# A change to a kernel

A Trainium2 kernel in raw Bass. Each change is traced through the code before it is run; then its result is given, and at the end why.

## The inputs

From the reference program:

~~~python
D_MODEL = 1024
BATCH = 1
SEQ = 256
DEPTH = 1
PLE_DIM = 256
D_FF = 2816
N_HEADS = 8
N_KV_HEADS = 2
HEAD_DIM = 64
HEADS_PER_GROUP = N_HEADS // N_KV_HEADS
NSA_WIDTH = N_HEADS * HEAD_DIM
KV_WIDTH = N_KV_HEADS * HEAD_DIM
S5_WIDTH = D_MODEL - NSA_WIDTH
S5_GROUP = 16
S5_GROUPS = S5_WIDTH // S5_GROUP
S5_STATE = 64
CMP_LEN = 32
CMP_STRIDE = 16
CMP_HIDDEN = 256
SEL_BLOCK = 64
SEL_TOPK = 16
WINDOW = 512
Q_BLOCK = 128
ROPE_THETA = 10000.0
RMS_EPS = 1e-6
NEG = -1e30
BIG = 1e9
IN_COLS = NSA_WIDTH + 6 * KV_WIDTH + 3 * N_HEADS + S5_WIDTH
DEPTH_2 = 2
CTX_LEN = 256
GRID_W = 64
N_BRANCH = 3
BRANCH_W = D_MODEL // 2
RET_HEADS = 4
RET_DK = BRANCH_W // RET_HEADS
DIFF_HEADS = 4
DIFF_DV = BRANCH_W // DIFF_HEADS
DIFF_DQK = DIFF_DV // 2
MLP_GROUPS = 4
MLP_GW = BRANCH_W // MLP_GROUPS
CHUNK = 128
RET_CHUNK = 128
ROPE_BASE = 10000.0
EPS = 1e-6
KV_SIZES = (BRANCH_W, BRANCH_W, BRANCH_W, BRANCH_W)
REST_SIZES = (BRANCH_W,) * 7 + (N_BRANCH * D_MODEL,)
def setup_inputs(seed=0):
    out = dict(first_inputs(seed))
    for name, value in second_inputs(seed + 1).items():
        if name != "x":
            out[name + "_2"] = value
    return out
def setup_inputs(seed=0):
    import zlib
    import numpy as np
    out = dict(_drawn_inputs(seed))
    spreads = {}
    factors = {'norm_mix': 3.14,
     'cmp_pe_k': 8.0,
     'cmp_pe_v': 2.784,
     's5_a_re': 8.0,
     's5_a_im': 2.718,
     's5_log_dt': 2.754,
     's5_b_re': 3.87,
     's5_b_im': 3.838,
     's5_c_re': 3.842,
     's5_c_im': 3.794,
     's5_b_glu': 8.0,
     'norm_ffn2': 2.827,
     'norm_ple': 6.127,
     'g_post_2': 2.675,
     'diff_lambda_q_2': 4.123,
     'diff_lambda_k_2': 8.0}
    for name, (base, spread) in spreads.items():
        noise = np.random.default_rng([zlib.crc32(name.encode()), seed]).standard_normal(out[name].shape)
        drawn = base * np.exp(spread * noise) if base else spread * noise
        out[name] = jnp.asarray(drawn.astype(out[name].dtype))
    for name, factor in factors.items():
        out[name] = (out[name] * factor).astype(out[name].dtype)
    return out
~~~

## The kernel

This version passes the check below. Parts that the changes do not touch are left out, as marked.

~~~python
from contextlib import ExitStack
import numpy as np
import concourse.bass as bass
from concourse import mybir
ACT = mybir.ActivationFunctionType
ALU = mybir.AluOpType
AX_X = mybir.AxisListType.X
F32 = mybir.dt.float32
F32R = mybir.dt.float32r
I32 = mybir.dt.int32
BF16 = mybir.dt.bfloat16
P = 128
AREA = 25472
D = 1024
KT = D // P
T = 256
# ... lines 17 to 22 left out
HEADS, HD = 8, 64
# ... lines 24 to 26 left out
CH = 4
NC = T // CH
# ... lines 29 to 52 left out
def stream_plan():
# ... lines 54 to 60 left out
    names.extend([("u", j) for j in range(4)] + [("kc",), ("vc",)])
# ... lines 62 to 67 left out
    names.extend([("plew", c) for c in range(2)] + [("pleg", j) for j in range(KT)])
# ... lines 69 to 77 left out
SPLIT_KINDS = ("ffn1", "ffn2", "u", "kc", "vc", "q", "ks", "kw", "vg", "pleg", "dk", "dq", "dv", "dg",
               "rk", "rq", "rv", "rg", "mv", "mu", "mg", "mlog", "wbo", "wo", "wout")
UNIT_WIDTH = lambda name: BW if name[0] == "wbo" and name[3] == 1 else UW
SPLIT_UNITS = [name for name in UNITS if name[0] in SPLIT_KINDS]
SPLIT = {name: n for n, name in enumerate(SPLIT_UNITS)}
FU = 3 * FT
LOW = {}
for _name in SPLIT_UNITS:
    _who = "pool" if _name[0] in ("wout", "pleg") else "dve"
    LOW[_name] = (_who, 1 + sum(1 for w, _ in LOW.values() if w == _who))
PACK = [
    ("g_ffn1", 8), ("g_mix", 8), ("g_ffn2", 8), ("g_ple", 8), ("g_final", 8), ("g_pre", 16), ("g_post", 16),
    ("b_mod", 48), ("pT", 512), ("ident", 128), ("ones", 128), ("rot64", 128), ("steps", 256),
]
PACK1 = [
    ("a_re", 16), ("a_im", 16), ("log_dt", 16), ("s5_d", 4), ("b_glu", 4), ("b_re", 512),
    ("b_im", 512), ("c_re", 512), ("c_im", 512), ("pe", 32), ("w2k", 128), ("w2v", 128),
    ("cos1", 256), ("sin1", 256), ("causal", 128), ("cmask", 32), ("cneg", 32), ("gmask", 2),
]
PACK2 = [
    ("lamq", 256), ("lamk", 256), ("ret_logit", 16), ("wsT", 1024), ("rot128", 128),
    ("cosr", 256), ("sinr", 256), ("cosd", 256), ("sind", 256), ("dist", 512), ("jrow", 4),
]
width = lambda parts: sum(n for _, n in parts)
OFF = {}
for _parts, _base in ((PACK, 0), (PACK1, width(PACK)), (PACK2, width(PACK))):
    for _k, (_name, _n) in enumerate(_parts):
# ... lines 105 to 111 stand in the diff
    + [(("cmpk",), "act"), (("cmpv",), "act"), (("s5y", 3), "dve"), (("turn",), "act"), (("kcmp",), "act"), (("vcmp",), "dve")]
    + [(("glu", j), "act") for j in range(4)]
    + [(("cscore",), "dve"), (("cprob",), "act")]
)
BANK_USES += [(None, None)] * (-len(BANK_USES) % 4)
BANK_USES += [(("wout", j), "dve") for j in range(KT)]
BANK_USES += [(("plew", _j), "act") for _j in range(4)] + [(("pleg", _j), "act") for _j in range(KT)]
for _l in range(LAYERS):
    for _n, _part in enumerate(HEAD_PARTS[_l] + SLOT_PARTS[_l]):
        _tiles, _who = (4 if _l == 0 else 2, "dve") if _part == "mv" else (4, "act")
        for _j in range(4):
            if _j < _tiles:
                BANK_USES += [((_part, _l, _j), _who)]
            _rope = RING_ROPES[_l].get(4 * (_n - len(HEAD_PARTS[_l])) + _j)
            if _rope:
                BANK_USES += [(("rope", _rope, _l, half), "dve") for half in range(2)]
    for _f in range(KT):
        BANK_USES += [(("mlog", _l, _b, _f), "act") for _b in range(3)]
        BANK_USES += [(("wbo", _l, _b, _f), "dve") for _b in range(3)]
    BANK_USES += [(("wo", _l, j), "act") for j in range(KT)]
    if _l == 0:
        BANK_USES += [(("woc", _l, j), "act") for j in range(LATE_HALF, KT)]
BANK = {}
_taken = {"act": 0, "dve": 0}
# ... lines 136 to 139 left out
    BANK[_name] = (_n % 4, _n, _eng, _taken[_eng])
NORMED = [0, 8, 16, 24]
# ... lines 142 to 168 left out
def two_block_kernel(nc, stream, mod_stream, cond, pack, pack2, bs_rows, x_in, ctx_in, out):
    with ExitStack() as es:
# ... lines 171 to 210 left out
        area = sb("area", [P, AREA])
# ... lines 212 to 241 left out
        cpow = cut(NST, 2, CH * 32)
        uT = cut(4, CH, NC)
        flat_u = area[:, Area.at - T * 4:Area.at]
        scan_decay = cut(NST, NC)
        lag = cut(CH - 1, 4, P)
        s5v = cut(24, NST)
        at_bT = Area.at
        bT = cut(CH, 2, 4 * P)
# ... lines 250 to 262 left out
        pwp = area[:, at_tables:at_tables + KT * T].rearrange("p (a b) -> p a b", a=KT)
# ... lines 264 to 304 left out
        def bank(b, a=0, n=512):
            return ps[:, 512 * b + a:512 * b + a + n]
# ... lines 307 to 313 left out
        act_evac = sem("act_evac")
# ... lines 315 to 322 left out
        normed_ready = sem("normed_ready")
# ... lines 324 to 330 left out
        S = {}
        def s(name):
            if name not in S:
                S[name] = sem(name)
            return S[name]
        EV = {"act": act_evac, "dve": dve_evac}
        def wait_taken(eng, name):
            _, _, who, count = BANK[name]
            eng.wait_ge(EV[who], count)
# ... lines 340 to 392 left out
        def _(pe):
            def unit(name, rounds=0):
# ... lines 395 to 408 left out
            all_p, all_t = slice(0, P), slice(0, T)
            def sumsq(n, tokens=T, at=0, b=7, tiles=range(KT)):
                for k in tiles:
                    pe.wait_ge(squares_ready, KT * n + k + 1)
                    src = (sq if n < 6 else sq2)[:, k, at:at + tokens]
                    m = pe.matmul(bank(b, 0, tokens), c("ones"), src, start=(k == 0), stop=(k == KT - 1), skip_group_check=True)
                    if k == KT - 1:
                        m.then_inc(sumsq_ready, 1)
            def ffn(tag, n_norm, n_ffn):
                sumsq(n_norm, T)
                def first_up():
                    wts = [split_unit((tag, w, 0)) for w in ("w1", "w3")]
                    for k in range(KT):
                        pe.wait_ge(normed_ready, NORMED[n_norm] + k + 1)
                        for half in range(2):
                            m = exact(bank(4, T * half, T), wts[half], (all_p, slice(P * k, P * k + P)),
                                      hn, (all_p, k, slice(0, T)), k == 0 and half == 0, k == KT - 1)
                            if k == KT - 1:
                                m.then_inc(units_multiplied, 1)
                def up(f, body=0):
                    for half, w in enumerate(("w1", "w3")):
                        wt = split_unit((tag, w, f), body)
                        for k in range(KT):
                            m = exact(bank(4 + f % 4, T * half, T), wt, (all_p, slice(P * k, P * k + P)),
                                      hn, (all_p, k, slice(0, T)), k == 0 and half == 0, k == KT - 1)
                        m.then_inc(units_multiplied, 1)
                def down(f, body=0, hidden=0):
                    wt = split_unit((tag, "w2", f), body)
                    pe.wait_ge(hidden_ready, FT * n_ffn + f + 1 + hidden)
                    for j in range(KT):
                        m = exact(bank(j // 2, T * (j % 2), T), wt, (all_p, slice(P * j, P * j + P)),
# ... lines 440 to 450 left out
            ffn("ffn1", 0, 0)
            sumsq(1, T)
            def project_pair(names, tokens, sem_, counts):
                wts = [split_unit(name) for name in names]
                for name in names:
                    bank_free(pe, name)
                for k in range(KT):
                    pe.wait_ge(sem_, counts[k])
                    for name, wt in zip(names, wts):
                        m = exact(bank(BANK[name][0], 0, tokens), wt, (all_p, slice(P * k, P * k + P)),
                                  hn, (all_p, k, slice(0, tokens)), k == 0, k == KT - 1)
                        if k == KT - 1:
                            m.then_inc(units_multiplied, 1)
            def project(name, tokens=T, cols=None, kt=KT, src=None):
                split = name in SPLIT
                wt = split_unit(name) if split else unit(name)
                bank_free(pe, name)
                b = BANK[name][0]
                for k in range(kt):
                    if split:
                        m = exact(bank(b, 0, tokens), wt, (all_p, slice(P * k, P * k + P)), hn, (all_p, k, slice(0, tokens)),
                                  k == 0, k == kt - 1)
                    else:
# ... lines 474 to 480 stand in the diff
                if k >= 2:
                    pe.wait_ge(s("bt_copied"), k - 1)
                for part in range(2):
                    for j in range(4):
                        m = pe.transpose(bank(4 + 2 * (k % 2) + part, P * j, P), bpow[k][:, part, P * j:P * j + P], c("ident"))
                m.then_inc(s("bt_turned"), 1)
            def lags():
                bank_free(pe, ("lags",))
                b = BANK["lags",][0]
                for j in range(4):
                    for part in range(2):
                        for r in range(4):
                            i = 4 * j + r
                            m = pe.matmul(ps[32 * r:32 * r + 32, 512 * b + 96 * j:512 * b + 96 * j + 96],
                                          bpow[0][:, part, 32 * i:32 * i + 32], cpow[:, i, part, 0:96],
                                          start=(part == 0), stop=(part == 1), skip_group_check=True)
                m.then_inc(s("lags_made"), 1)
            def s5_in(j):
                if j == 0:
                    pe.wait_ge(s("bt_copied"), 4)
                else:
                    pe.wait_ge(s("s5_prod"), j)
                wait_taken(pe, ("u", j))
                for part in range(2):
                    for q in range(CH):
                        for r in range(4):
                            rows = slice(32 * r, 32 * r + 32)
                            o = bank(4 + r, NC * part, NC)
                            w = bT[rows, q, part, P * j:P * j + P]
                            if q == 0:
                                m = pe.matmul(o, w, uT[rows, j, 0, :], start=True, stop=False, skip_group_check=True)
                            else:
                                m = pe.matmul(o[:, 1:NC], w, uT[rows, j, CH - q, 0:NC - 1], start=False, stop=(q == CH - 1),
                                              skip_group_check=True)
                m.then_inc(s("s5_bu"), 1)
            def s5_out(j):
                bank_free(pe, ("s5y", j))
                if j == 0:
                    wait_taken(pe, ("lags",))
# ... lines 520 to 522 left out
                for t in range(CH):
                    for part in range(2):
                        for r in range(4):
                            pe.matmul(ps[32 * r:32 * r + 32, 512 * b + NC * t:512 * b + NC * t + NC],
                                      cpow[:, 4 * j + r, part, 32 * t:32 * t + 32], x[:, part, r, :],
                                      start=(t == 0 and part == 0), stop=(t == 0 and part == 1), skip_group_check=True)
                for t in range(1, CH):
                    for q in range(1, t + 1):
                        m = pe.matmul(bank(b, NC * t, NC), lag[:, t - q, j, :], uT[:, j, q, :], start=False, stop=(q == t),
                                      skip_group_check=True)
                m.then_inc(s("s5_y"), 1)
            rotations = [[6], [0, 1], [2, 3], [4, 5]]
            turned_tiles = [("kc",), ("q", 1), ("q", 3), ("kw",)]
            def rotate(n):
                bank_free(pe, ("rot", n))
                wait_taken(pe, turned_tiles[n])
                for h_, z in enumerate(rotations[n]):
                    m = pe.matmul(bank(BANK["rot", n][0], T * h_, T), c("rot64"), zq[:, z, :], start=(h_ == 0), stop=True,
                                  skip_group_check=True)
                m.then_inc(s("rotated"), 1)
            def project_gates(cc_):
                wt = split_unit(("vg", cc_))
                for tt in range(2):
                    if cc_ == 0:
                        bank_free(pe, ("vg", tt))
                    for k in range(3 * cc_, min(3 * cc_ + 3, KT)):
                        m = exact(bank(BANK["vg", tt][0], 0, 280), wt, (all_p, slice(280 * (k - 3 * cc_), 280 * (k - 3 * cc_) + 280)),
# ... lines 550 to 555 stand in the diff
            turn_input(2)
# ... lines 557 to 563 stand in the diff
            project(("q", 1))
            project(("q", 2))
            rotate(1)
            project(("q", 3))
            project(("ks",))
            s5_out(0)
            s5_in(1)
            project(("kw",))
            rotate(2)
            project_gates(0)
            rotate(3)
            project_gates(1)
            s5_out(1)
            s5_in(2)
            project_gates(2)
            s5_out(2)
            s5_in(3)
            for cc_ in range(4):
                wts = [unit((tag, cc_)) for tag in ("cmpk", "cmpv")]
                if cc_ == 0:
                    pe.wait_ge(s("blk_ready"), 2)
                    for tag in ("cmpk", "cmpv"):
                        bank_free(pe, (tag,))
                for lp in range(4 * cc_, 4 * cc_ + 4):
# ... lines 588 to 594 left out
            def scores(p):
# ... lines 596 to 603 left out
                rows = [slice(HD * g, HD * g + HD) for g in range(2)]
                o = [bank(4 + 2 * (p % 2) + g) for g in range(2)]
                for g in range(2):
                    pe.matmul(o[g][:, 0:P], zq[rows[g], j, 0:P], zq[rows[g], 4 + br, 0:P], start=True, stop=False, skip_group_check=True)
                for g in range(2):
                    pe.matmul(o[g][:, P:3 * P], zq[rows[g], j, P:2 * P], zq[rows[g], 4 + br, 0:2 * P],
# ... lines 610 to 659 left out
            for cc_ in range(2):
                wt = unit(("glu", cc_))
                for j in (2 * cc_, 2 * cc_ + 1):
# ... lines 663 to 690 left out
            wts = [split_unit(("wout", j)) for j in range(2)]
            for n, k in enumerate((4, 5, 6, 7, 0, 1, 2, 3)):
                if k >= 4:
                    pe.wait_ge(s("s5_low"), k - 3)
                else:
                    pe.wait_ge(s("o_taken"), k + 1)
                for j in range(2):
                    m = exact(bank(BANK["wout", j][0], 0, T), wts[j], (all_p, slice(P * k, P * k + P)),
                              hn, (all_p, k, slice(0, T)), n == 0, n == KT - 1)
                    if n == KT - 1:
                        m.then_inc(units_multiplied, 1)
            for j in range(2, KT):
                wt = split_unit(("wout", j))
                bank_free(pe, ("wout", j))
                for k in range(KT):
                    m = exact(bank(BANK["wout", j][0], 0, T), wt, (all_p, slice(P * k, P * k + P)),
                              hn, (all_p, k, slice(0, T)), k == 0, k == KT - 1)
                m.then_inc(units_multiplied, 1)
            ffn("ffn2", 2, 1)
            sumsq(3, T, T, 6)
            for cc_ in range(2):
                wt = unit(("plew", cc_))
                for j in range(4):
                    if j % 2 == 0:
# ... lines 715 to 726 stand in the diff
                if j >= 3:
                    sumsq(5, 2 * T, tiles=[j - 3])
            def context_half(name):
                wt = split_unit(name)
                bank_free(pe, name)
                pe.wait_ge(s("ctx_modulated"), KT)
                for k in range(KT):
                    exact(bank(BANK[name][0], T, T), wt, (all_p, slice(P * k, P * k + P)),
                          hn, (all_p, k, slice(T, 2 * T)), k == 0, k == KT - 1)
            def residual_halves(names):
                wts = [w_parts(name) for name in names]
                for k in range(KT):
                    pe.wait_ge(s("modulated"), k + 1)
                    for name, wt in zip(names, wts):
                        m = exact(bank(BANK[name][0], 0, T), wt, (all_p, slice(P * k, P * k + P)),
                                  hn, (all_p, k, slice(0, T)), False, k == KT - 1)
                        if k == KT - 1:
                            m.then_inc(units_multiplied, 1)
            context_half(("dk", 0, 0))
            sumsq(5, 2 * T, tiles=range(KT - 3, KT))
            pe.wait_ge(block2_loaded, 32)
            context_half(("dk", 0, 1))
            def project2(name, l, tokens, ctx_by_tile=False):
                wt = split_unit(name)
                bank_free(pe, name)
                o = bank(BANK[name][0], 0, tokens)
                for k in range(KT):
                    if ctx_by_tile:
                        pe.wait_ge(s("ctx_modulated"), KT * l + k + 1)
                    m = exact(o, wt, (all_p, slice(P * k, P * k + P)), hn, (all_p, k, slice(0, tokens)), k == 0, k == KT - 1)
                    if k == (3 if tokens > T else 5):
                        head_sum()
                m.then_inc(units_multiplied, 1)
            def project_values(part, l, cc_, tiles):
                wt = split_unit((part, l, cc_))
                for tt in range(tiles):
                    if cc_ == 0:
                        bank_free(pe, (part, l, tt))
                    for k in range(2):
                        m = exact(bank(BANK[part, l, tt][0]), wt, (all_p, slice(BW * k, BW * k + BW)),
                                  hn, (all_p, 2 * cc_ + k, slice(P * tt, P * tt + P)), cc_ == 0 and k == 0, cc_ == 3 and k == 1,
                                  x_stationary=True)
                    if part == "mv" and cc_ == 3 and tt < tiles - 1:
# ... lines 770 to 793 left out
            def diff(l, step):
                nd = len(DIFF[l])
                if step < nd:
# ... lines 797 to 801 left out
                    for m_ in range(2):
                        rows = slice(HD * m_, HD * m_ + HD)
                        keys = slice(T * st, 2 * T)
                        q0 = T * st + P * qt
                        pe.matmul(bank(4 + m_, T * st, 2 * T - T * st), diffz[rows, 4 + hh, q0:q0 + P], diffz[rows, hh, keys],
# ... lines 807 to 889 left out
            for l in range(LAYERS):
# ... lines 891 to 899 left out
                else:
                    for j in range(LATE_HALF, KT - 1):
                        merged_context(j)
                    sumsq(7, b=5)
                    merged_context(KT - 1)
                    project_pair([("dq", l, 0), ("dq", l, 1)], T, s("modulated"), [KT + k + 1 for k in range(KT)])
# ... lines 906 to 909 left out
                    for j in range(4):
                        project2(("rq", l, j), l, T)
                        if j == 1:
                            sumsq(8, T, T, 6)
# ... lines 914 to 919 left out
                for cc_ in range(4):
                    project_values("dv", l, cc_, 4)
                    if l == 1 and cc_ == 1:
# ... lines 923 to 951 left out
                for f in range(KT):
                    for b in range(3):
                        project2(("mlog", l, b, f), l, tok)
                    for b in range(3):
# ... lines 956 to 960 left out
                        for k in range(4):
                            c0 = BW * (b % 2) + P * k
                            m = exact(bank(BANK["wbo", l, b, f][0], 0, tok), wt, (all_p, slice(c0, c0 + P)),
                                      (branch_hi[b], branch_lo[b]), (all_p, k, slice(0, tok)), k == 0, k == 3)
                        if b != 0:
                            m.then_inc(units_multiplied, 1)
                def merge_out(name, tiles=range(KT), at=0, tokens=tok, bank_of=None):
                    b = BANK[bank_of or name][0]
                    for k in tiles:
                        pe.wait_ge(s("y_low"), KT * name[1] + k + 1)
                        y = [v.rearrange("p (a b) -> p a b", a=1) for v in merged_parts(name[1], k)]
                        m = exact(bank(b, 0, tokens), w_parts(name), (all_p, slice(P * k, P * k + P)),
                                  y, (all_p, 0, slice(at, at + tokens)), k == 0, k == KT - 1)
# ... lines 974 to 983 left out
                def merged_context(j):
                    bank_free(pe, ("woc", 0, j))
                    merge_out(("wo", 0, j), at=T, tokens=T, bank_of=("woc", 0, j)).then_inc(units_multiplied, 1)
# ... lines 987 to 992 left out
                for j in range(2, KT):
                    split_unit(("wo", l, j))
                    bank_free(pe, ("wo", l, j))
                    if l == 0 and j >= LATE_HALF:
                        merge_out(("wo", l, j), tokens=T).then_inc(s("half_merged"), 1)
# ... lines 998 to 1001 left out
                    else:
                        sumsq(6 + 3 * l, tok, tiles=[j - 2])
# ... lines 1004 to 1006 left out
                else:
                    sumsq(6 + 3 * l, tok, tiles=(KT - 2, KT - 1))
        @block.scalar
        def _(act):
# ... lines 1011 to 1021 left out
            def root(n, src, tokens, sumsq_sem, count, width, done, col=0):
                if sumsq_sem is not None:
                    act.wait_ge(sumsq_sem, count)
                link(act.activation(lnr[:, col:col + tokens], src, ACT.Ln, bias=eps[:, 0:1], scale=1.0 / width))
                act.activation(rstd[:, col:col + tokens], lnr[:, col:col + tokens], ACT.Exp, scale=-0.5).then_inc(done, 1)
            done = [0]
            def high_part(name, body=0):
# ... lines 1029 to 1033 left out
                act.activation(w_parts(name)[0][:, 0:w], ring[:, u % RING, 0:w], ACT.Copy).then_inc(hi_ready, 1)
# ... lines 1035 to 1045 left out
            def ffn(tag, n):
# ... lines 1047 to 1049 left out
                def gated_high(f, count):
                    act.wait_ge(s("gated"), count)
                    act.activation(hid[0][:, f % 4, :], sil[:, f % 4, :], ACT.Copy).then_inc(s("hid_high"), 1)
# ... lines 1053 to 1087 left out
            def take(name, dst, func=ACT.Copy, tokens=T, unit=None, **kw):
                prepare(unit or name)
                product(act, *(unit or name))
                act.activation(dst, bank(BANK[name][0], 0, tokens), func, **kw).then_inc(act_evac, 1)
            def hn_high(n):
                for k in range(KT):
                    act.wait_ge(s("norm_full"), KT * n + k + 1)
                    act.activation(hn[0][:, k, 0:T], sq[:, k, 0:T], ACT.Copy).then_inc(s("hn_high"), 1)
# ... lines 1096 to 1099 left out
            high_parts(2)
            root(0, bank(7, 0, T), T, sumsq_ready, 1, D, rstd_ready)
            hn_high(0)
            high_parts(1)
            act.wait_ge(s("cond_loaded"), 32)
            for st in range(2):
                act.activation(cond_silu(st), cond_silu(st), ACT.Silu).then_inc(cs_ready, 1)
            ffn("ffn1", 0)
            act.wait_ge(s("turns_ready"), 1)
            act.activation(costab[:, :, :], costab[:, :, :], ACT.Sin, scale=TWO_PI)
            act.activation(sintab[:, :, :], sintab[:, :, :], ACT.Sin, scale=TWO_PI).then_inc(s("tables_ready"), 1)
            root_table()
            high_parts(2)
            squares(1, h, resid_ready, [k // 2 + 1 for k in range(KT)])
            root(1, bank(7, 0, T), T, sumsq_ready, 2, D, rstd_ready)
            hn_high(1)
            high_parts(1)
            def take_input(j):
                prepare(("u", j))
                product(act, "u", j)
                act.activation(uT[:, j, :, :], bank(BANK["u", j][0], 0, T).rearrange("p (c r) -> p r c", r=CH), ACT.Copy)\
                    .then_inc(act_evac, 1)
            def copy_turned(k):
                act.wait_ge(s("bt_turned"), k + 1)
# ... lines 1124 to 1133 stand in the diff
            take_input(3)
            copy_turned(2)
            copy_turned(3)
# ... lines 1137 to 1149 stand in the diff
            def fill(kv, src):
                bv = blk[:, kv, :].rearrange("p (l g c) -> p c g l", l=16, g=2)
                sv = src.rearrange("p (c l two) -> p c l two", l=8, two=2)
                for g in range(2):
                    for par in range(2):
                        for half in range(2):
                            m = act.activation(bv[HD * par:HD * par + HD, 0:NCMP, g, 8 * half:8 * half + 8],
# ... lines 1157 to 1162 stand in the diff
            take(("ks",), zq[:, 4, :])
            act.wait_ge(s("roped"), 1)
            fill(0, zq[:, 6, :])
            take(("kw",), zq[:, 5, :])
            prepare(("vg", 2))
            product(act, "vg", 2)
            for tt in range(2):
                b = BANK["vg", tt][0]
                act.activation(gates[:, tt, :], bank(b, 256, 24), ACT.Sigmoid)
                act.activation(vtok[:, tt, :], bank(b, 0, 280), ACT.Copy).then_inc(act_evac, 1)
            for kv, tag in enumerate(("cmpk", "cmpv")):
                product(act, tag, 3)
                rows = slice(32 * kv, 32 * kv + 32)
                act.activation(gelu_rows[rows, :], bank(BANK[tag,][0], 0, 256)[rows, :], ACT.Gelu_apprx_tanh).then_inc(act_evac, 1)
            for j in range(4):
                wait_taken(act, ("s5y", j))
                act.activation(yg[:, j, :], yg[:, j, :], ACT.Gelu_apprx_tanh).then_inc(s("gelu_ready"), 1)
            act.wait_ge(s("cmp_turned"), 1)
            act.activation(ghid.rearrange("p k (h c) -> p k h c", h=2), bank(BANK["turn",][0], 0, P).rearrange("p (h k c) -> p k h c", h=2, k=2),
                           ACT.Copy).then_inc(act_evac, 1)
            act.wait_ge(s("kcmp"), 1)
            for g in range(2):
                m = act.activation(kbd[HD * g:HD * g + HD, 16 * g:16 * g + 16], bank(BANK["kcmp",][0], 0, 16)[HD * g:HD * g + HD, :],
                                   ACT.Copy)
            m.then_inc(act_evac, 1)
            for j in range(4):
                take(("glu", j), sg[:, j, :], ACT.Sigmoid, unit=("glu", j // 2), bias=c("b_glu", j, j + 1))
            act.wait_ge(s("cmp_shifted"), 1)
            act.activation(cex, csc, ACT.Exp, scale=HD ** -0.5).then_inc(s("cmp_exp"), 1)
            for step in range(12):
                if step < 8:
                    act.wait_ge(s("maxes"), step + 1)
                    st = stat[:, step % 3, :]
                    for g in range(2):
                        for qt in range(2):
                            v = slice(P * qt, P * qt + P + P * qt)
# ... lines 1199 to 1201 left out
                if step == 0:
                    act.wait_ge(s("cmp_probsT"), 1)
                    act.activation(pct, bank(BANK["cprob",][0], 0, 2 * P), ACT.Copy).then_inc(act_evac, 1)
                if 2 <= step <= 9:
# ... lines 1206 to 1209 left out
                    act.activation(pt[:, p % 2, :, :], ps[:, 0:1024].rearrange("p (g c) -> p g c", g=2)[:, :, 0:384], ACT.Copy)\
                        .then_inc(s("pt_ready"), 1)
                if step in (3, 4):
                    for j in (2 * step - 6, 2 * step - 5):
                        act.wait_ge(s("s5_out"), j + 1)
                        act.activation(hn[0][:, 4 + j, 0:T], oT[:, 4 + j, :], ACT.Copy).then_inc(s("s5_high"), 1)
                if step >= 5 and step % 2 == 1:
                    j = (step - 5) // 2
                    act.wait_ge(s("weighed"), 2 * j + 2)
                    act.activation(hn[0][:, j, 0:T], bank(2 + j % 2, 0, T), ACT.Copy).then_inc(s("o_high"), 1)
            n_wout = BANK["wout", 0][3]
            root_table()
            for k in range(KT):
                prepare(("wout", k))
                squares(2, h, dve_evac, [n_wout + k for k in range(KT)], range(k, k + 1))
            wait_taken(act, ("glu", 3))
            act.dma_start(pk[:, width(PACK):width(PACK + PACK2)], pack2).then_inc(block2_loaded, 16)
            act.dma_start(hc[:, :, :], ctx_in).then_inc(block2_loaded, 16)
            root(2, bank(7, 0, T), T, sumsq_ready, 3, D, rstd_ready)
            hn_high(2)
            high_parts(1)
            ffn("ffn2", 1)
            root_table()
            act.wait_ge(block2_loaded, 32)
# ... lines 1234 to 1244 stand in the diff
                    if k in parts:
                        prepare(parts[k])
                    act.wait_ge(scaled_ready[st], KT * l + k + 1)
                    v = slice(T * st, T * st + T)
                    act.activation(hn[0][:, k, v], sq2[:, k, v], ACT.Identity, bias=mods[:, l, k, st:st + 1])\
                        .then_inc(s(("x_high", "ctx_high")[st]), 1)
            act.wait_ge(s("cond_kept"), 2)
            modulated_high(0, 1, {4: ("pleg", 1)})
            for j in range(KT + 2):
                if j < KT:
                    take(("pleg", j), plg[:, j, :], ACT.Sigmoid)
                if j == KT - 1:
                    root_table()
                if j >= 2:
                    k = j - 2
                    act.wait_ge(resid_ready, 8 + k + 1)
                    act.activation(sq[:, k, 0:T], h[:, k, :], ACT.Square)
                    act.activation(sq[:, k, T:2 * T], h[:, k, :], ACT.Square, scale=c("g_final", k, k + 1)).then_inc(squares_ready, 1)
            act.wait_ge(sumsq_ready, 6)
            link(act.activation(lnr[:, 0:T], bank(7, 0, T), ACT.Ln, bias=eps[:, 0:1], scale=1.0 / D))
            act.activation(aux[:, 8, 0:T], lnr[:, 0:T], ACT.Exp, scale=-1.0).then_inc(s("final_square"), 1)
            act.activation(rstd[:, 0:T], lnr[:, 0:T], ACT.Exp, scale=-0.5).then_inc(rstd_ready, 1)
            act.wait_ge(rstd_ready, 5)
            act.wait_ge(s("final_mean"), 1)
# ... lines 1269 to 1272 left out
            def diff(l, step):
# ... lines 1274 to 1282 left out
                if 1 <= step <= nd:
# ... lines 1284 to 1287 left out
                    act.activation(aux[:, 6 + n % 2, T * st:2 * T], bank(6, T * st, 2 * T - T * st), ACT.Copy)\
# ... lines 1289 to 1294 left out
            def scale_keys(l):
                act.wait_ge(s("k_turned"), 8 * l + 4)
                for hh in range(2):
                    for tt in range(2):
                        for dr in range(2):
                            m = act.activation(ktok[:, dr, T * hh + P * tt:T * hh + P * tt + P], bank(4, T * hh + P * tt, P), ACT.Copy,
# ... lines 1301 to 1328 left out
            def branch_high(l, b):
                tok = 2 * T if l == 0 else T
                for g in range(4):
# ... lines 1332 to 1336 left out
                    act.activation(branch_hi[b][:, g, 0:tok], branches[b][:, g, 0:tok], ACT.Copy).then_inc(s("branch_high"), 1)
# ... lines 1338 to 1345 left out
            for l in range(LAYERS):
# ... lines 1347 to 1357 left out
                def take_part(part, js):
                    t_ = 2 * T if part[1] == "k" else tok
                    z, at = (diffz if part[0] == "d" else retz), (0 if part[1] == "k" else 4)
                    for j in js:
                        take((part, l, j), z[:, at + j, 0:t_], tokens=t_)
# ... lines 1363 to 1398 left out
                for tt in range(4):
                    take(("dv", l, tt), diffv[:, tt, :], tokens=BW, unit=("dv", l, 3))
                if l == 0:
                    act.wait_ge(s("lay_dve"), 3)
                for slot, name in enumerate(slot_units(l)):
# ... lines 1404 to 1407 left out
                    if part == "dg":
                        take(name, diffz[:, 8 + j, 0:tok], ACT.Silu, tokens=tok)
                        if slot >= DIFF_SLOT[l]:
                            root_table()
                    if part == "rk":
                        take(name, retz[:, j, 0:2 * T], tokens=2 * T)
                    if part == "rq":
                        take(name, retz[:, 4 + j, 0:tok], tokens=tok)
                    if part == "rv" and j == 3:
                        for tt in range(4):
                            take(("rv", l, tt), retv[:, tt, :], tokens=BW, unit=name)
                    if part == "rg":
                        take(name, retz[:, 8 + j, 0:tok], tokens=tok)
                    if part == "mu" and j == 0:
                        act.wait_ge(s("diff_scaled"), HEAD_AT[l + 1])
                    if part == "mu":
                        take(name, mlpu[:, j, 0:tok], tokens=tok)
                    if part == "mg":
                        take(name, mlpu[:, 4 + j, 0:tok], ACT.Silu, tokens=tok)
# ... lines 1427 to 1449 left out
                def y_high(k):
                    act.wait_ge(s("merged"), KT * l + k + 1)
                    act.activation(merged_parts(l, k)[0][:, 0:tok], ymrg[:, k, 0:tok], ACT.Copy).then_inc(s("y_high"), 1)
                for f in range(KT):
                    if 2 <= f < (5 if l == 0 else KT):
                        y_high(f - 2)
                    for b in range(3):
# ... lines 1457 to 1461 left out
                        take(("mlog", l, b, f), aux[:, 3 * (f % 2) + b, 0:tok], ACT.Sigmoid, tokens=tok)
# ... lines 1463 to 1470 left out
                def keep_scaled(j, at, o):
                    st = at // T
                    return act.activation(unnormed[:, j, at:at + T], o, ACT.Copy, scale=pgate[:, l, j, st:st + 1])
                act.wait_ge(mods_ready, (3, 7)[l])
                for j in range(KT):
# ... lines 1476 to 1487 left out
                    keep_scaled(j, 0, bank(BANK["wo", l, j][0], 0, T)).then_inc(act_evac, 1)
                root(6, bank(7, 0, T), T, sumsq_ready, (7, 11)[l], D, s("out_rstd"))
                def take_context(j):
# ... lines 1491 to 1493 left out
                    act.activation(unnormed[:, j, T:2 * T], o, ACT.Copy, scale=pgate[:, 0, j, 1:2]).then_inc(act_evac, 1)
        @block.vector
        def _(dve):
# ... lines 1497 to 1502 left out
            def norm(n, gain):
                dve.wait_ge(rstd_ready, n + 1)
                for k in range(KT + 2):
# ... lines 1506 to 1508 left out
                    if k >= 2:
                        dve.wait_ge(s("hn_high"), KT * n + k - 1)
                        tt_(hn[1][:, k - 2, 0:T], sq[:, k - 2, 0:T], hn[0][:, k - 2, 0:T].bitcast(F32), ALU.subtract)\
                            .then_inc(normed_ready, 1)
# ... lines 1513 to 1701 left out
            def state_space(j):
                dve.wait_ge(s("s5_y"), j + 1)
                in_order = lambda v: v.rearrange("p (c r) -> p c r", r=CH)
                stt(in_order(yg[:, j, :]), uT[:, j, :, :].rearrange("p r c -> p c r"), c("s5_d", j, j + 1),
                    bank(BANK["s5y", j][0], 0, T).rearrange("p (r c) -> p c r", r=CH), ALU.mult, ALU.add)\
# ... lines 1707 to 1709 left out
            low_until(("kc",))
# ... lines 1711 to 1827 left out
            def modulated(l, st, x, gain, r, lows={}):
                v = slice(T * st, T * st + T)
# ... lines 1830 to 1839 left out
            def add_out(l, st, x, done, tiles):
                v = slice(T * st, T * st + T)
# ... lines 1842 to 1854 left out
            for j in range(KT):
                wait_taken(dve, ("pleg", j))
                link(tt_(plg[:, j, :], plg[:, j, :], pwp[:, j, :], ALU.mult))
# ... lines 1858 to 2102 left out
        def _(pool):
# ... lines 2104 to 2143 left out
            link(ts(col(GS), col(GS), INV2PI, None, ALU.mult))
            link(ts(col(GS), col(GS), 0.5, -0.5, ALU.min, ALU.max))
            link(ts(col(GC), col(GS), 0.25, None, ALU.add))
            link(ts(col(K), col(GC), MAGIC, MAGIC, ALU.add, ALU.subtract))
            tt_(col(GC), col(GC), col(K), ALU.subtract).then_inc(s("angle_ready"), 1)
            exact_exp(col(R), col(LRE))
            link(ts(col(TMP), col(GS), 4.0, None, ALU.mult))
            link(ts(col(K), col(TMP), MAGIC, MAGIC, ALU.add, ALU.subtract))
            tt_(col(G4), col(TMP), col(K), ALU.subtract)
            link(tt_(col(R4), col(R), col(R), ALU.mult))
            tt_(col(R4), col(R4), col(R4), ALU.mult).then_inc(s("fourth_ready"), 1)
            pool.wait_ge(s("angle_sin"), 1)
            link(tt_(col(LR), col(R), col(COS), ALU.mult))
            link(ts(col(PR), col(LR), 1.0, None, ALU.subtract))
            link(tt_(col(QI), col(R), col(SIN), ALU.mult))
            pool.wait_ge(s("norm2_inverted"), 1)
            for dst, x, y, op in ((CR, PR, QI, ALU.add), (CI, QI, PR, ALU.subtract)):
                link(tt_(col(dst), col(x), c("a_re"), ALU.mult))
                link(tt_(col(TMP), col(y), c("a_im"), ALU.mult))
                link(tt_(col(dst), col(dst), col(TMP), op))
                tt_(col(dst), col(dst), col(DEN), ALU.mult).then_inc(s("coefs_ready"), 1)
                pool.wait_ge(s("coefs_ready"), 1 if dst == CR else 2)
            wide = lambda v: v.rearrange("p (a b) -> p a b", b=32)
            cp = lambda part, k: cpow[:, :, part, 32 * k:32 * k + 32]
# ... lines 2168 to 2174 stand in the diff
            def decay_tables(l, hh):
                n = 4 * l + hh
                f, b = dmat[:, hh, :], aux[:, 9, :]
                three = lambda v: v.rearrange("p (a b) -> p a b", a=2)
                pool.wait_ge(s("decay_exp"), 2 * n + 1)
                link(pool.affine_select(out=three(f), in_=three(f), compare_op=ALU.is_ge, fill=0.0, base=0,
                                        pattern=[[-P, 2], [1, T]], channel_multiplier=-1))
                pool.wait_ge(s("decay_exp"), 2 * n + 2)
                pool.affine_select(out=three(b), in_=three(b), compare_op=ALU.is_ge, fill=0.0, base=0,
                                   pattern=[[P, 2], [-1, T]], channel_multiplier=1).then_inc(s("decay_masked"), 1)
                pool.wait_ge(s("decay_masked"), 2 * n + 1)
                pool.tensor_tensor(f, f, b, ALU.add).then_inc(s("decay_masked"), 1)
            def ret(l, step):
                if step < len(RET[l]) and RET[l][step][0] == 0:
                    n, (st, hh) = RET_AT[l] + step, RET[l][step]
                    k = 4 * l + hh
                    if hh == 0:
                        pool.wait_ge(s("states_ready"), 2 * l + 2)
                    if n >= 2:
                        pool.wait_ge(s("ret_out"), n - 1)
                    pool.wait_ge(s("state_decay"), 2 * k + 2)
                    for dr in range(2):
                        v = slice(T * dr, T * dr + T)
                        pool.tensor_tensor(aux[:, 2 + n % 2, v], retz[:, 4 + hh, 0:T], aux[:, 4 + k % 2, v], ALU.mult)\
# ... lines 2199 to 2215 left out
def weight_stream(a):
# ... lines 2217 to 2233 left out
    kc, vc, ks, vs, kw, vw = (w[:, at[n]:at[n + 1]] for n in range(6))
    for name, part in (("kc", kc), ("vc", vc), ("ks", ks), ("kw", kw)):
# ... lines 2236 to 2252 left out
    for n in range(2):
        put(("plew", n), ple[4 * n:4 * n + 4].transpose(1, 0, 2))
# ... lines 2255 to 2360 left out
~~~

## The check

Each version is built for the chip and then run in the instruction-level simulator with its race detector on. The run must end, and the outputs must be finite and agree with the reference within bounds. A version can fail by a data race, a semaphore race, a deadlock, NaN or inf, wrong values, a read of memory that it has not written, or a refusal by the build. The simulator fills memory that was never written with NaN and refuses most reads of bytes that still belong to an earlier tile.

## Change 1, to the kernel above

~~~diff
--- before.py
+++ after.py
@@ -105,7 +105,7 @@
         OFF[_name] = (_base + width(_parts[:_k]), _n)
 NPK = width(PACK) + max(width(PACK1), width(PACK2))
 BANK_USES = (
-    [(("u", j), "act") for j in range(4)] + [(("kc",), "act"), (("vc",), "act"), (("lags",), "act")]
+    [(("lags",), "act")] + [(("u", j), "act") for j in range(4)] + [(("kc",), "act"), (("vc",), "act")]
     + [(("q", 0), "act"), (("rot", 0), "dve"), (("q", 1), "act"), (("q", 2), "act"), (("rot", 1), "dve"), (("q", 3), "act")]
     + [(("ks",), "act"), (("s5y", 0), "dve"), (("kw",), "act"), (("rot", 2), "dve")]
     + [(("vg", 0), "act"), (("vg", 1), "act"), (("rot", 3), "dve"), (("s5y", 1), "dve"), (("s5y", 2), "dve")]
@@ -474,7 +474,6 @@
                         m = pe.matmul(bank(b, 0, tokens), wt[:, P * k:P * k + P], src[:, k, 0:tokens],
                                       start=(k == 0), stop=(k == kt - 1))
                 m.then_inc(units_multiplied, 1)
-            project_pair([("u", 0), ("u", 1)], T, normed_ready, [NORMED[1] + k + 1 for k in range(KT)])
             def turn_input(k):
                 if k == 0:
                     pe.wait_ge(s("decay_ready"), 1)
@@ -550,6 +549,8 @@
                                   hn, (all_p, k, slice(P * tt, P * tt + P)), k == 0, k == KT - 1, x_stationary=True)
                 m.then_inc(units_multiplied, 1)
             turn_input(0)
+            lags()
+            project_pair([("u", 0), ("u", 1)], T, normed_ready, [NORMED[1] + k + 1 for k in range(KT)])
             turn_input(1)
             project(("u", 2))
             project(("u", 3))
@@ -557,7 +558,6 @@
             turn_input(3)
             project(("kc",))
             project(("vc",))
-            lags()
             s5_in(0)
             project(("q", 0))
             rotate(0)
@@ -715,12 +715,13 @@
                         b = BANK["plew", 2 * cc_ + j // 2][0]
                         if cc_ == 0 and j == 0:
                             pe.wait_ge(resid_ready, 8)
+                        if cc_ == 1 and j == 0:
+                            sumsq(4)
                     for k in range(2):
                         m = pe.matmul(bank(b, T * (j % 2), T), wt[:, P * (2 * j + k):P * (2 * j + k) + P],
                                       c("pT", T * k, T * k + T), start=(k == 0 and j % 2 == 0), stop=(k == 1),
                                       skip_group_check=True)
                 m.then_inc(units_multiplied, 1)
-            sumsq(4)
             project_pair([("pleg", 0), ("pleg", 1)], T, normed_ready, [NORMED[3] + k + 1 for k in range(KT)])
             for j in range(2, KT):
                 project(("pleg", j))
@@ -1124,10 +1125,17 @@
                 b = 4 + 2 * (k % 2)
                 act.activation(bT[:, k, :, :].rearrange("p a b -> p (a b)"), ps[:, 512 * b:512 * b + 1024], ACT.Copy)\
                     .then_inc(s("bt_copied"), 1)
+            copy_turned(0)
+            act.wait_ge(s("lags_made"), 1)
+            act.wait_ge(s("lag_cleared"), 1)
+            for r in range(4):
+                rows = slice(32 * r, 32 * r + 32)
+                m = act.activation(lag[rows, :, :, 32 * r:32 * r + 32],
+                                   bank(BANK["lags",][0], 0, 384)[rows, :].rearrange("p (j l o) -> p l j o", j=4, l=CH - 1), ACT.Copy)
+            m.then_inc(act_evac, 1)
             take_input(0)
             load_mod(act, EARLY_MODS + 1)
             take_input(1)
-            copy_turned(0)
             copy_turned(1)
             take_input(2)
             load_mod(act, EARLY_MODS + 2)
@@ -1137,13 +1145,6 @@
             take(("kc",), zq[:, 6, :])
             load_mod(act, EARLY_MODS + 3)
             take(("vc",), vcT)
-            act.wait_ge(s("lags_made"), 1)
-            act.wait_ge(s("lag_cleared"), 1)
-            for r in range(4):
-                rows = slice(32 * r, 32 * r + 32)
-                m = act.activation(lag[rows, :, :, 32 * r:32 * r + 32],
-                                   bank(BANK["lags",][0], 0, 384)[rows, :].rearrange("p (j l o) -> p l j o", j=4, l=CH - 1), ACT.Copy)
-            m.then_inc(act_evac, 1)
             take(("q", 0), zq[:, 0, :])
             load_mod(act, EARLY_MODS + 4)
             take(("q", 1), zq[:, 1, :])
@@ -1157,6 +1158,7 @@
                                                sv[HD * g:HD * g + HD, half:half + NCMP, :, par], ACT.Copy)
                 m.then_inc(s("blk_filled"), 1)
             act.wait_ge(s("blk_cleared"), 2)
+            wait_taken(act, ("vc",))
             fill(1, vcT)
             take(("q", 2), zq[:, 2, :])
             take(("q", 3), zq[:, 3, :])
@@ -1234,11 +1236,14 @@
             for k in range(KT):
                 act.activation(sq[:, k, T:2 * T], hc[:, k, :], ACT.Square).then_inc(squares_ready, 1)
             squares(4, h, resid_ready, [4 + k // 2 + 1 for k in range(KT)])
-            for j in range(4):
-                take(("plew", j), pwp[:, 2 * j:2 * j + 2, :].rearrange("p a b -> p (a b)"), tokens=2 * T, unit=("plew", j // 2))
+            def take_embedding(js):
+                for j in js:
+                    take(("plew", j), pwp[:, 2 * j:2 * j + 2, :].rearrange("p a b -> p (a b)"), tokens=2 * T, unit=("plew", j // 2))
+            take_embedding((0, 1))
             root(4, bank(7, 0, T), T, sumsq_ready, 5, D, rstd_ready)
             hn_high(3)
             prepare(("pleg", 0))
+            take_embedding((2, 3))
             root(3, bank(6, 0, T), T, sumsq_ready, 4, D, s("ctx_rstd"), T)
             def modulated_high(l, st, parts={}):
                 for k in range(KT):
@@ -2168,7 +2173,7 @@
             pool.tensor_copy(cp(0, 0), wide(c("c_re")))
             ts(cp(1, 0), wide(c("c_im")), -1.0, None, ALU.mult).then_inc(s("outs_ready"), 1)
             pool.memset(lag, 0.0).then_inc(s("lag_cleared"), 1)
-            pool.wait_ge(s("lags_made"), 1)
+            pool.wait_ge(s("bt_turned"), CH)
             pool.memset(blk, 0.0).then_inc(s("blk_cleared"), 1)
             pool.memset(kbd, 0.0).then_inc(s("blk_cleared"), 1)
             low_until(("wout", KT - 1))
~~~

### Trace

1. The hunks in order.
 - `BANK_USES`: `("lags",)` moves from index 6 to index 0. `u` moves to 1..4, `kc` to 5, `vc` to 6.
 - PE: the first `project_pair` of u0 and u1 leaves its place before `turn_input`.
 - PE: `lags()` and that pair now follow `turn_input(0)`.
 - PE: the old `lags()` after `project(("vc",))` is gone.
 - PE: `sumsq(4)` moves between the two `plew` units (bank 7, `sumsq_ready`).
 - ACT: `copy_turned(0)` and the lag copy come before `take_input(0)`, and their old places are removed.
 - ACT: `wait_taken(act, ("vc",))` is added before `fill(1, vcT)`.
 - ACT: the `plew` takes are split 0,1 and 2,3 around `root(4, ...)`, `hn_high(3)` and `prepare(("pleg", 0))`.
 - Pool: the `blk`/`kbd` clears wait `bt_turned` >= 4 in place of `lags_made` >= 1.

2. Banks and counts. `BANK[_name] = (_n % 4, _n, _eng, _taken[_eng])`. New banks: lags 0, u0 1, u1 2, u2 3, u3 0, kc 1, vc 2, q0 3. Old: u0..u3 0..3, kc 0, vc 1, lags 2, q0 3. All seven are "act", so the counts become lags 1, u0..u3 2..5, kc 6, vc 7, and q0 stays 8. The ACT order is the lag copy, `take_input` 0..3, kc, vc, q0, each with one increment. The counts match. The list length is the same, so every later index and bank is unchanged.

3. Does `lags()` overwrite a bank still in use? It writes bank 0, where ffn1's `down` left its sums (`bank(j // 2, ...)`). As index 0 it has no earlier entry in `BANK_USES` to wait for, and the body of `bank_free` is left out. Before `turn_input(0)`, PE runs `sumsq(1, T)`, which waits `squares_ready` 9..16. ACT makes those in `squares(1, h, resid_ready, [k // 2 + 1 ...])`, so the last ones follow `resid_ready` 4, one count per bank of two tiles. Banks 0..3 have therefore been taken into `h` before PE leaves `sumsq(1)`. Closed by that wait, without `normed_ready`.

4. `turn_input(0)` before the norm. It writes banks 4 and 5. The ffn1 `up` results there were used before `down` (`pe.wait_ge(hidden_ready, ...)`). Bank 7 holds the norm's sum, which ACT's `root(1, ...)` reads, and `turn_input(1)` writes banks 6 and 7. That call follows `project_pair`, whose `normed_ready` waits come from a norm needing `rstd_ready` 2. The root has therefore read bank 7. Closed.

5. Operands of `lags()`. It reads `bpow[0]` and `cpow[..., 0:96]`, powers 0, 1 and 2. The only printed wait before it on that subject is `pe.wait_ge(s("decay_ready"), 1)` in `turn_input(0)`. Formerly `normed_ready` and several unit waits also came first. The pool writes power 0 (`outs_ready`); the writers of powers 1 and 2 and of `decay_ready` are left out. All four `turn_input` calls rely on `decay_ready` alone for their tables, and its name matches `scan_decay`, but the order of the cpow writes before it cannot be shown. This stays an unseen residue.

6. Can PE, ACT and the table makers wait in a ring? PE in `turn_input(0)` waits `decay_ready`. ACT has done `high_parts(2)`, `hn_high(1)`, `high_parts(1)`, then `copy_turned(0)`, which waits `bt_turned` 1, then `lags_made` 1 and `lag_cleared` 1. PE reaches both PE signals without any act_evac. `lag_cleared` follows `outs_ready` in the pool with no wait between. No ACT table step lies among the moved lines. The three high parts are ahead of the pair's two `split_unit` waits. A ring would need DVE to wait for a u product before `decay_ready`, for example a low part of u3. The DVE lines are left out. `low_until(("kc",))` stands after the state-space helpers; nothing printed shows such a wait.

7. Evacuations. The pair writes banks 1 and 2 while ACT reads bank 0. `project(("u", 3))` writes bank 0 and its `bank_free` concerns index 0, lags, act_evac 1. kc in bank 1 concerns u0, vc in bank 2 concerns u1. q0 in bank 3 concerns u2. The lag copy uses `BANK["lags",][0]`, so it follows the move, as `take_input` does. `turn_input(2)` waits `bt_copied` 1, now given earlier. `s5_in(0)` still waits `bt_copied` 4. `s5_out(0)` has `wait_taken(pe, ("lags",))`, now 1, which is exactly the lag copy.

8. Start flags in bank 0. Each of the four j column ranges has start on part 0 and stop on part 1 in the same 32-row quadrant. The Trainium skill (PSUM) says `first_mm` clears bits over bank and quadrant, not data. Range j is complete in that quadrant before range j+1 starts, so no open sum is lost. It holds in bank 0 as in bank 2.

9. `vcT` on ACT. `take(("vc",), vcT)` writes it and `fill(1, vcT)` reads it on the same engine. Formerly vc was index 5, so q1 (index 9) needed it freed, and `take(("q", 1), ...)` carried that order. Now vc is index 6 and the matching user is q2 (index 10), taken after the fill. The old path is lost. The new line waits act_evac 7, the vc count, and closes it. For kc the matching path is `wait_taken(pe, turned_tiles[0])`, then `roped`, still explicit. The u tiles have `wait_taken(pe, ("u", j))` in `s5_in`, and rotations likewise name their q tiles.

10. Pool clears. If `blk` shares bytes with `bpow`, the clear must follow all transposes and the lag products. `lags_made` now rises before `turn_input(1)`, so it would be too early. `bt_turned` reaches `CH` = 4 after `turn_input(3)`, which PE issues after `lags()`. The Trainium skill (TensorE) says matmuls complete in program order, so 4 covers both. ACT does not need `blk_cleared` until the fill, after q1, and PE gets to `turn_input(3)` needing `decay_ready`, `normed_ready`, `bt_copied` 1 and 2, u units and lags' evacuation, none of which waits for the clear. No ring. Any DVE waiter on `lags_made` in the left-out lines would become early; none is printed.

11. `copy_turned(0)` writes `bT` earlier. It follows ACT's `root(1)` and `hn_high(1)`, hence the end of ffn1 on PE. The pair then reads `hn` and weight parts. Whether `bT` shares bytes with something the DVE still uses is in left-out lines. `uT` is now written later, which only helps its scratch view `flat_u`.

12. `sumsq(4)` and the takes. The order of `sumsq_ready` stays: sumsq(3) gives 4, sumsq(4) gives 5. It waits `squares_ready` 33..40, which ACT raises before `take_embedding((0, 1))`. Units: plew 0 fills banks 0 and 1, ACT takes those by product plew 0, while PE writes bank 7, then 2 and 3. `root(4)` needs sumsq_ready 5, and PE reaches it without ACT's later work. `hn_high(3)` needs the norm after `rstd_ready` 4, which `root(4)` gives.

13. `take_embedding((2, 3))` comes after `prepare(("pleg", 0))` and calls `prepare(("plew", 1))`. The body of `prepare` is left out. PE's plew 1 waits on no ACT evacuation, so the pleg preparation finds no ring through it. pleg0 and pleg1 reuse banks 0 and 1 (plew 0, 1 taken); pleg2 and pleg3 reuse 2 and 3, taken before ACT's pleg takes. act_evac order is still plew 0..3, then pleg. DVE reads `pwp` only after `wait_taken(dve, ("pleg", j))`, so after all plew counts. `norm(3)` rewrites `sq` only after sumsq(4) has read it, through `rstd_ready`.

14. Weighing. Every printed hazard closes: bank 0 by `sumsq(1)`, bank 7 by `normed_ready`, `blk` by `bt_turned` 4, `vcT` by the new wait. The riskiest new access is the early read of `cpow` and `bpow[0]` in `lags()`, held by `decay_ready` 1, whose producer is not printed. A hidden early table use or DVE wait would show as a race or a deadlock. The forecast is a pass.

Verdict before the run: it passes the check (chance of passing: 79 in 100).

### Result

The version passed the check. It also gave the right result on a Trainium2 chip.

## Why change 1 passed

A near version failed with a data race:

~~~text
RaceCondition: Single-core race (core 0)
READ(area) without proper synchronization with prior op WRITE(area) which is Pool instruction #87, but this READ is only synchronized with Pool instructions through #86.
Prior Instruction I-13662 :  PL Memset wait:S[lags_made]>=1 out=[dt.float32@area_set+23936:[[25472, 128], [1, 1024]]] mode=Const constant=0  update:S[blk_cleared]++1
Current Instruction I-834 :  PE Matmult out=[dt.float32@ps_set+3584:[[4096, 128], [1, 128]]] in=[dt.float32@pk_set+632:[[4492, 128], [1, 128]], dt.float32@area_set+23936:[[25472, 128], [1, 128]]] start_tensor_calc=True stop_tensor_calc=True is_transpose=True tile_size=(128, 128) tile_position=(0, 0) 
~~~

From that version to this one:

~~~diff
--- before.py
+++ after.py
@@ -1159,4 +1159,5 @@
                 m.then_inc(s("blk_filled"), 1)
             act.wait_ge(s("blk_cleared"), 2)
+            wait_taken(act, ("vc",))
             fill(1, vcT)
             take(("q", 2), zq[:, 2, :])
@@ -2173,5 +2174,5 @@
             ts(cp(1, 0), wide(c("c_im")), -1.0, None, ALU.mult).then_inc(s("outs_ready"), 1)
             pool.memset(lag, 0.0).then_inc(s("lag_cleared"), 1)
-            pool.wait_ge(s("lags_made"), 1)
+            pool.wait_ge(s("bt_turned"), CH)
             pool.memset(blk, 0.0).then_inc(s("blk_cleared"), 1)
             pool.memset(kbd, 0.0).then_inc(s("blk_cleared"), 1)
~~~

The easiest break is Pool's clear of `blk`. The near version's message shows `PL Memset wait:S[lags_made]>=1` writing `area` at 23936, 1024 columns, and a PE transpose (`is_transpose=True`) reading 128 columns from 23936. So the clear covers bytes that `turn_input` still reads. With `lags()` moved to directly after `turn_input(0)`, `lags_made` rises before `turn_input(1)`, `turn_input(2)` and `turn_input(3)`, and orders none of their reads.

`pool.wait_ge(s("bt_turned"), CH)` keeps this right. `CH = 4`, and each `turn_input` ends in `m.then_inc(s("bt_turned"), 1)`, so 4 is reached only after the last transposes. `lags()` is issued earlier on PE, and the Trainium skill (TensorE) says matmuls complete in program order, so its reads are covered too. Before the change, `lags()` came after all four turns, and `lags_made` carried that order.

The near version also lacked `wait_taken(act, ("vc",))` before `fill(1, vcT)`. It names the `vc` count, 7, for ACT's own earlier write of `vcT`. Its message does not show that fault; a race without this line is likely but not run. The deciding rule, a write by one engine and a read of the same bytes by another must be ordered, comes from the message and the code.

The trace in hindsight. The forecast was right. Step 10 decided it: `lags_made` "would be too early", and `bt_turned` at 4 covers turns and lags. Step 9 correctly found the lost `vcT` order: q1 is index 9 and shared a bank with vc at 5; vc at 6 now pairs with q2 at index 10. The counts lags 1, u 2 to 5, kc 6, vc 7 recount correctly, as do `squares_ready` 33..40 and `sumsq_ready` 4 then 5. Steps 3, 5, 6, 10, 11 and 13 leaned in part on left-out lines: `bank_free`, the `cpow` writers before `decay_ready`, DVE waits, other `lags_made` waiters, the neighbours of `bT`, the body of `prepare`. The pass settles these for the simulator; on the chip one right result is reported.

To carry over. When a producer is moved ahead of other readers on its queue, check each wait on its semaphore for buffers that those later readers still use, and when bank indices shift, check which same-engine write-to-read orders had rested on the old bank reuse.
